# A change to a kernel

A Trainium2 kernel in Tile. Each change is traced through the code before it is run; then its result is given, and at the end why.

## The inputs

From the reference program:

~~~python
D_MODEL = 1024
BATCH = 1
SEQ = 256
DEPTH = 1
D_MIX = D_MODEL
HEAD_DIM = 64
NSA_HEADS = 8
NSA_KV_HEADS = 2
NSA_WIDTH = NSA_HEADS * HEAD_DIM
KV_W = NSA_KV_HEADS * HEAD_DIM
CONV_GROUPS = 8
CONV_WIDTH = D_MIX - NSA_WIDTH
CONV_K = 3
CMP_BLK = 32
CMP_STRIDE = 16
SEL_BLK = 64
SEL_TOPN = 8
WINDOW = 512
Q_BLK = 64
FORCE_SCORE = 1e4
REL_BUCKETS = 32
REL_MAX_DIST = 128
PEER_HEADS = 8
PEER_NKEYS = 128
PEER_EXPERTS = PEER_NKEYS * PEER_NKEYS
PEER_QDIM = 128
PEER_TOPK = 16
PEER_CHUNK = 128
EPS = 1e-6
IN_SIZES = (NSA_WIDTH, KV_W, KV_W, KV_W, KV_W, KV_W, KV_W, NSA_HEADS * 3,
            CONV_WIDTH, CONV_WIDTH, CONV_WIDTH)
IN_COLS = sum(IN_SIZES)
SPLIT_POINTS = tuple(int(v) for v in np.cumsum(IN_SIZES)[:-1])
ATT_HEADS = 8
ATT_HEAD_DIM = 128
ATT_WIDTH = ATT_HEADS * ATT_HEAD_DIM
MOBA_BLOCK = 256
MOBA_TOPK = 3
Q_CHUNK = 128
ROPE_THETA = 500000.0
ROPE_DIM = ATT_HEAD_DIM // 4
GDN_HEADS = 8
GDN_KDIM = 128
GDN_VDIM = 128
GDN_KWIDTH = GDN_HEADS * GDN_KDIM
def setup_inputs(seed=0):
    out = dict(first_inputs(seed))
    for name, value in second_inputs(seed + 1).items():
        if name != "x":
            out[name + "_2"] = value
    return out
def setup_inputs(seed=0):
    import zlib
    import numpy as np
    out = dict(_drawn_inputs(seed))
    spreads = {}
    factors = {'ln_ffn_g': 2.837, 'cmp_pe_k': 8.0, 'norm_attn_g': 3.153, 'norm_conv_g': 3.226}
    for name, (base, spread) in spreads.items():
        noise = np.random.default_rng([zlib.crc32(name.encode()), seed]).standard_normal(out[name].shape)
        drawn = base * np.exp(spread * noise) if base else spread * noise
        out[name] = __import__('jax').numpy.asarray(drawn.astype(out[name].dtype))
    for name, factor in factors.items():
        out[name] = (out[name] * factor).astype(out[name].dtype)
    return out
~~~

## The kernel

This version passes the check below. Parts that the changes do not touch are left out, as marked.

~~~python
import numpy as np
from contextlib import ExitStack
import concourse.bass as bass
import concourse.tile as tile
from concourse import mybir
from concourse._compat import with_exitstack
F32 = mybir.dt.float32
F32R = mybir.dt.float32r
F16 = mybir.dt.float16
I32 = mybir.dt.int32
U32 = mybir.dt.uint32
AF = mybir.ActivationFunctionType
ALU = mybir.AluOpType
AX = mybir.AxisListType
PSUM = bass.MemoryType.PSUM
EPS = 1e-6
NEG = -1e30
class Loads:
    def __init__(self, eng, pool, order, ahead, tag):
        self.eng, self.pool, self.order, self.n, self.tag = eng, pool, order, ahead, tag
        self.loaded = self.used = 0
        self.t = {}
    def fill(self):
        while self.loaded < min(self.used + self.n, len(self.order)):
            t = self.pool.tile([128, 1024], F32, tag=self.tag, name=self.tag)
            self.eng.dma_start(t, self.order[self.loaded])
            self.t[self.loaded] = t
            self.loaded += 1
    def next(self):
        self.fill()
        t = self.t.pop(self.used)
        self.used += 1
        return t
class Splits:
    def __init__(self, nc, loads, pool, ahead):
        self.nc, self.loads, self.pool, self.n = nc, loads, pool, ahead
        self.eng = nc.vector
        self.cut = self.used = 0
        self.hl = {}
        self.part = None
    def upper(self, n=3):
        if self.part is None and self.cut < min(self.used + n, len(self.loads.order)):
            t = self.loads.next()
            h = self.pool.tile([128, 1024], F32R, tag="wh", name="wh")
            self.nc.scalar.copy(h, t)
            self.part = t, h
    def fill(self, n=None):
        n = self.n if n is None else n
        while self.cut < min(self.used + n, len(self.loads.order)):
            self.upper(n)
            t, h = self.part
            l = self.pool.tile([128, 1024], F32R, tag="wl", name="wl")
            self.eng.tensor_tensor(l, t, h.bitcast(F32), op=ALU.subtract)
            self.hl[self.cut] = (h, l)
            self.cut += 1
            self.part = None
            self.loads.fill()
    def take(self, n):
        self.fill(n)
        r = [self.hl.pop(self.used + i) for i in range(n)]
        self.used += n
        return r
    def next(self):
        self.fill(1)
        r = self.hl.pop(self.used)
        self.used += 1
        self.fill()
        return r
class Robin:
    def __init__(self, width):
        self.active, self.queue, self.width = [], [], width
    def add(self, gen):
        self.queue.append(gen)
    def step(self):
        if self.queue and len(self.active) < self.width:
            self.active.append(self.queue.pop(0))
        for g in list(self.active):
            try:
                next(g)
            except StopIteration:
                self.active.remove(g)
        return bool(self.active or self.queue)
    def drain(self):
        while self.step():
            pass
# ... lines 86 to 94 left out
def tile_block(ctx, tc, a, VEC, out):
    nc = tc.nc
    V, S, P, T = nc.vector, nc.scalar, nc.gpsimd, nc.tensor
    ctx.enter_context(tc.manual_schedule())
    const = ctx.enter_context(tc.tile_pool(reuse_waits="tile", name="const", bufs=1))
    raw = ctx.enter_context(tc.tile_pool(reuse_waits="tile", name="raw", bufs=4))
    spl = ctx.enter_context(tc.tile_pool(reuse_waits="tile", name="spl", bufs=3))
    act = ctx.enter_context(tc.tile_pool(reuse_waits="tile", name="act", bufs=1))
    mmp = ctx.enter_context(tc.tile_pool(reuse_waits="tile", name="mmp", bufs=2, space=PSUM))
# ... lines 104 to 106 left out
    def vc(name, i=0, n=None):
        b, o, w = VEC[name]
        return blobs[b][:, o + i:o + i + (w - i if n is None else n)]
    cn = vc
# ... lines 111 to 114 left out
    hH = act.tile([128, 8, 256], F32R, name="hH")
    hL = act.tile([128, 8, 256], F32R, name="hL")
    modT = const.tile([128, 48], F32, name="modT")
    w1 = Loads(nc.sync, raw, [a["w1"][i] for i in range(a["w1"].shape[0])], 4, "raw")
    ws = Splits(nc, w1, spl, 2)
    ph1 = ExitStack()
    nsa = ph1.enter_context(tc.tile_pool(reuse_waits="tile", name="nsa", bufs=1))
    n2 = ph1.enter_context(tc.tile_pool(reuse_waits="tile", name="n2", bufs=2))
    mp = ExitStack()
    modp = mp.enter_context(tc.tile_pool(reuse_waits="tile", name="modp", bufs=1))
    modr = mp.enter_context(tc.tile_pool(reuse_waits="tile", name="modr", bufs=6))
# ... lines 126 to 129 left out
    w1.n = 1
    w1.fill()
    ordr = [u for k in range(8) for u in (8 + k, k)] + list(range(16, 48))
    m1 = Loads(nc.sync, modr, [a["wmod"][i] for i in ordr], 6, "mod")
    m1.fill()
    cb_ = modp.tile([128, 1024], F32, name="cb_")
    for i in range(2):
        ps = mmp.tile([128, 512], F32, tag="mm", name="cps_")
        T.matmul(ps, lhsT=ones[0:1], rhs=crow[:, 512 * i:512 * i + 512], start=True, stop=True)
        S.activation(cb_[:, 512 * i:512 * i + 512], ps, AF.Silu)
    def rstd_bc(parts, n, name, pool=n2):
        ps = mmp.tile([128, 256], F32, tag="mm", name="ss")
# ... lines 142 to 144 left out
        S.activation(r, ps, AF.Sqrt, bias=epst, scale=1.0 / n)
        V.reciprocal(r, r)
        return r
    def mod_col():
        if m1.used == 48:
            return
        u = ordr[m1.used]
        t = m1.next()
        V.tensor_tensor_reduce(t, t, cb_, 1.0, 0.0, ALU.mult, ALU.add, modT[:, u:u + 1])
        m1.fill()
# ... lines 155 to 161 left out
    cw1 = nsa.tile([128, 2, 32, 64], F32, name="cw1")
    bias = nsa.tile([128, 8, 256], F32, name="bias")
    S.activation(sq, xT, AF.Square)
    V.tensor_scalar(b1p, vc("bmod", 8, 8), 1.0, None, op0=ALU.add)
    rs = rstd_bc([sq[:, k] for k in range(8)], 1024, "rs")
    for k in range(8):
        P.tensor_tensor(xr[:, k], xT[:, k], rs, op=ALU.mult)
    ws.eng = P
    for k in range(8):
        mod_col()
        V.tensor_scalar(A1[:, k:k + 1], modT[:, 8 + k:9 + k], b1p[:, k:k + 1], vc("lnmix", k, 1), op0=ALU.add, op1=ALU.mult)
        mod_col()
        V.tensor_tensor(modT[:, k:k + 1], modT[:, k:k + 1], vc("bmod", k, 1), op=ALU.add)
        t = n2.tile([128, 256], F32, tag="aff", name="aff")
# ... lines 176 to 187 stand in the diff
                f()
    def unit_T(parts=None):
        H, L = ws.next()
        ps = mmp.tile([128, 256], F32, tag="mm", name="pj")
        split3(nc, ps, [((H[:, 128 * k:128 * k + 128], L[:, 128 * k:128 * k + 128]), x) for k, x in enumerate(parts or h_parts)], half_way)
        return ps
    def units_T(outs, parts):
        hl = ws.take(len(outs))
        for k, (xh, xl) in enumerate(parts):
            for ps, (H, L) in zip(outs, hl):
                wh, wl = H[:, 128 * k:128 * k + 128], L[:, 128 * k:128 * k + 128]
                T.matmul(ps, lhsT=wh, rhs=xh, start=(k == 0), stop=False)
                T.matmul(ps, lhsT=wh, rhs=xl, start=False, stop=False)
                T.matmul(ps, lhsT=wl, rhs=xh, start=False, stop=(k == 7))
    h_parts = [(hH[:, k], hL[:, k]) for k in range(8)]
    kcT = nsa.tile([128, 2, 256], F32, name="kcT")
    kall = nsa.tile([128, 528], F32, name="kall")
    V.memset(kall, 0.0)
    qT = nsa.tile([128, 4, 256], F32, name="qT")
    vN = nsa.tile([128, 2, 256], F32, name="vN")
    gT = nsa.tile([24, 256], F32, name="gT")
    gN = nsa.tile([128, 2, 24], F32, name="gN")
    zc = nsa.tile([128, 4, 258], F32, name="zc")
    V.memset(zc, 0.0)
    oc = nsa.tile([128, 4, 256], F32, name="oc")
# ... lines 213 to 226 stand in the diff
            for tt in range(2):
                s = slice(128 * tt, 128 * tt + 128)
                for kk in range(4):
                    k = 4 * u + kk
                    cs = slice(256 * kk, 256 * kk + 256)
# ... lines 232 to 249 stand in the diff
            yield
            V.tensor_tensor(zc[:, i, 2:258], unit_T(), ccs, op=ALU.mult)
            yield
            y = n2.tile([128, 256], F32, tag="y", name="y")
            w = lambda j: vc("convw", 3 * i + j, 1)
            V.tensor_scalar(y, zc[:, i, 2:258], w(2), None, op0=ALU.mult)
            V.scalar_tensor_tensor(y, zc[:, i, 1:257], w(1), y, ALU.mult, ALU.add)
            V.scalar_tensor_tensor(y, zc[:, i, 0:256], w(0), y, ALU.mult, ALU.add)
            V.tensor_tensor(oc[:, i], unit_T(), y, op=ALU.mult)
            yield
    kcmp = kall[:, 512:528]
    PcT = nsa.tile([128, 2, 128], F32, name="PcT")
    Vbd = nsa.tile([128, 4, 128], F32, name="Vbd")
    vrep = nsa.tile([16, 128], F32, name="vrep")
    V.memset(vrep, 0.0)
    def compress():
        for i, (w2, pe) in enumerate((("wk2", "pek"), ("wv2", "pev"))):
            blk = n2.tile([128, 32, 15], F32, tag="blk", name="blk")
            src = kcT[:, i]
            win = bass.AP(tensor=src.tensor, offset=src.offset, ap=[src.ap[0], [1, 32], [16, 15]])
            V.tensor_tensor(blk, win, vc(pe).unsqueeze(2).to_broadcast([128, 32, 15]), op=ALU.add)
            yield
            ps = [px.tile([128, 16], F32, tag=t, name="cps") for t in ("t", "o")]
            for l in range(32):
                for g in range(2):
                    T.matmul(ps[g][64 * g:64 * g + 64, 0:15], lhsT=cw1[64 * g:64 * g + 64, i, l], rhs=blk[64 * g:64 * g + 64, l],
# ... lines 276 to 278 left out
            gl = n2.tile([128, 16], F32, tag="gl", name="gl")
# ... lines 280 to 282 left out
            if i == 0:
                p2 = px.tile([128, 16], F32, tag="t", name="cp2")
                T.matmul(p2[:, 0:15], lhsT=vc(w2), rhs=gl[:, 0:15], start=True, stop=True)
                yield
                V.tensor_copy(kcmp[:, 0:15], p2[:, 0:15])
            else:
                p2 = px.tile([16, 128], F32, tag="t", name="cp3")
                T.matmul(p2[0:15], lhsT=gl[:, 0:15], rhs=vc(w2), start=True, stop=True)
                yield
                V.tensor_copy(vrep[0:15], p2[0:15])
                p3 = px.tile([128, 128], F32, tag="t", name="cp4")
                T.matmul(p3, lhsT=cn("rep")[0:16], rhs=vrep, start=True, stop=True)
                yield
                V.tensor_tensor(Vbd, cn("hm").rearrange("p (m c) -> p m c", m=4), p3.unsqueeze(1).to_broadcast([128, 4, 128]), op=ALU.mult)
    def cmp_attn():
        for tt in range(2):
            ps = [px.tile([128, 4, 16], F32, tag="t", name="sc") for _ in range(2)]
            for h in range(8):
                p0 = 64 * (h // 4)
                T.matmul(ps[h // 4][:, h % 4], lhsT=qT[p0:p0 + 64, h % 4, 128 * tt:128 * tt + 128], rhs=kcmp[p0:p0 + 64],
                         start=True, stop=True)
            yield
            e = n2.tile([128, 8, 16], F32, tag="ce", name="ce")
            m = n2.tile([128, 8, 1], F32, tag="cm", name="cm")
            for g in range(2):
                V.tensor_tensor(e[:, 4 * g:4 * g + 4], ps[g], vc("cbias", 128 * tt + 64 * g, 64).rearrange("p (h n) -> p h n", h=4), op=ALU.add)
            V.tensor_reduce(m, e, axis=AX.X, op=ALU.max)
            V.tensor_tensor(e, e, m.to_broadcast([128, 8, 16]), op=ALU.subtract)
            S.activation(e, e, AF.Exp)
            yield
            V.tensor_reduce(m, e, axis=AX.X, op=ALU.add)
            V.reciprocal(m, m)
            V.scalar_tensor_tensor(m, gN[:, tt].rearrange("p (h b) -> p h b", b=3)[:, :, 0:1], cn("rowm")[:, tt:tt + 1], m, ALU.mult, ALU.mult)
            V.tensor_tensor(e, e, m.to_broadcast([128, 8, 16]), op=ALU.mult)
            pt = px.tile([128, 128], F32, tag="t", name="ct")
            T.transpose(pt, e.rearrange("p h n -> p (h n)"), cn("ident"))
            yield
            S.copy(PcT[:, tt], pt)
    ops = {}
    def head(h):
        m, g = h % 4, h // 4
        p0 = 64 * g
        s1 = px.tile([128, 512], F32, tag="s1", name="s1", bufs=1)
        s0 = px.tile([128, 256], F32, tag="s0", name="s0", bufs=1)
        ks = kall[p0:p0 + 64, 0:512]
        T.matmul(s1, lhsT=qT[p0:p0 + 64, m, 128:256], rhs=ks, start=True, stop=True)
        T.matmul(s0, lhsT=qT[p0:p0 + 64, m, 0:128], rhs=ks.rearrange("p (b k) -> p b k", b=2)[:, :, 0:128], start=True, stop=True)
        yield
        e1 = n2.tile([128, 2, 256], F32, tag="e1", name="e1")
        e0 = n2.tile([128, 2, 128], F32, tag="e0", name="e0")
        mx = n2.tile([128, 4], F32, tag="mx", name="mx")
        sm = n2.tile([128, 4], F32, tag="sm", name="sm")
        for b in range(2):
            V.tensor_tensor_reduce(e0[:, b], s0[:, 128 * b:128 * b + 128], bias[:, h, 128:256], 1.0, NEG, ALU.add, ALU.max, mx[:, b:b + 1])
            V.tensor_tensor_reduce(e1[:, b], s1[:, 256 * b:256 * b + 256], bias[:, h], 1.0, NEG, ALU.add, ALU.max, mx[:, 2 + b:3 + b])
        V.tensor_scalar(mx, mx, -1.0, None, op0=ALU.mult)
        yield
        for b in range(2):
            S.activation(e0[:, b], e0[:, b], AF.Exp, bias=mx[:, b:b + 1], accum_out=sm[:, b:b + 1])
            S.activation(e1[:, b], e1[:, b], AF.Exp, bias=mx[:, 2 + b:3 + b], accum_out=sm[:, 2 + b:3 + b])
        yield
        V.reciprocal(sm, sm)
        V.tensor_tensor(sm.rearrange("p (t b) -> p t b", t=2), sm.rearrange("p (t b) -> p t b", t=2), gN[:, :, 3 * h + 1:3 * h + 3], op=ALU.mult)
# ... lines 346 to 349 left out
        t0 = px.tile([128, 2, 256], F32, tag="t", name="t0")
        t1 = px.tile([128, 2, 128], F32, tag="t", name="t1")
        for b in range(2):
            T.transpose(t0[:, b, 0:128], e0[:, b], cn("ident"))
            T.transpose(t0[:, b, 128:256], e1[:, b, 0:128], cn("ident"))
            T.transpose(t1[:, b], e1[:, b, 128:256], cn("ident"))
        yield
        p0t = n2.tile([128, 2, 256], F32, tag="p0", name="p0t")
        p1t = n2.tile([128, 2, 128], F32, tag="p1", name="p1t")
        S.copy(p0t, t0)
        V.tensor_copy(p1t, t1)
        yield
        if g == 0:
            ops[m] = px.tile([128, 256], F32, tag="o", name="ops")
            T.matmul(ops[m], lhsT=Vbd[:, m], rhs=PcT.rearrange("p t k -> p (t k)"), start=True, stop=False, skip_group_check=True)
        o = ops[m]
        for b in range(2):
            vs = lambda kt: vN[:, kt, 128 * b + 64 * g:128 * b + 64 * g + 64]
            last = (b == 1 and g == 1)
            T.matmul(o[p0:p0 + 64], lhsT=vs(0), rhs=p0t[:, b], start=False, stop=False, skip_group_check=True)
            T.matmul(o[p0:p0 + 64, 128:256], lhsT=vs(1), rhs=p1t[:, b], start=False, stop=last, skip_group_check=True)
        yield
        if g == 1:
            S.copy(oa[:, m], ops.pop(m))
    mix = {}
    heads_done = []
# ... lines 376 to 384 stand in the diff
        S.activation(dum, epst, AF.Sqrt)
        sqm = n2.tile([128, 4, 256], F32, tag="sqm", name="sqm", bufs=1)
        S.activation(sqm, oa, AF.Square)
        yield
        ps = px.tile([128, 256], F32, tag="t", name="ss")
        for k in range(4):
            T.matmul(ps, lhsT=ones, rhs=sqm[:, k], start=(k == 0), stop=(k == 3))
        yield
        r = n2.tile([128, 256], F32, tag="rs", name="rs")
        S.activation(r, ps, AF.Sqrt, bias=epst, scale=1.0 / 512)
        yield
        V.reciprocal(r, r)
        ahl = nsa.tile([128, 2, 4, 256], F32R, tag="xr", name="ahl")
        for k in range(4):
            t = n2.tile([128, 256], F32, tag="aff", name="aff")
            V.scalar_tensor_tensor(t, oa[:, k], vc("nmix", k, 1), r, ALU.mult, ALU.mult)
            S.copy(ahl[:, 0, k], t)
            P.tensor_tensor(ahl[:, 1, k], t, ahl[:, 0, k].bitcast(F32), op=ALU.subtract)
            mix[k] = ahl[:, 0, k], ahl[:, 1, k]
# ... lines 404 to 435 stand in the diff
    V.scalar_tensor_tensor(A2, modT[:, 32:40], 1.0, vc("lnffn"), ALU.add, ALU.mult)
    ps = px.tile([128, 256], F32, tag="s1", name="ss", bufs=1)
    for i in range(4):
# ... lines 439 to 462 stand in the diff
    T.matmul(ss2, lhsT=ones, rhs=sq2[:, 7], start=False, stop=True)
    rs2 = n2.tile([128, 256], F32, tag="rs", name="rs2")
    S.activation(rs2, ss2, AF.Sqrt, bias=epst, scale=1.0 / 1024)
    V.reciprocal(rs2, rs2)
    prev = None
    for k in range(9):
        if k < 8:
            t = n2.tile([128, 256], F32, tag="aff", name="aff")
            V.scalar_tensor_tensor(t, xT[:, k], A2[:, k:k + 1], rs2, ALU.mult, ALU.mult)
            S.activation(hH[:, k], t, AF.Identity, bias=modT[:, 24 + k:25 + k])
        if prev is not None:
            V.scalar_tensor_tensor(hL[:, k - 1], prev, modT[:, 23 + k:24 + k], hH[:, k - 1].bitcast(F32), ALU.add, ALU.subtract)
        prev = t
    q2 = [mmp.tile([128, 256], F32, tag="mm", name="pj") for _ in range(2)]
    units_T(q2, h_parts)
# ... lines 478 to 489 left out
    actp = pe_.enter_context(tc.tile_pool(reuse_waits="tile", name="actp", bufs=NA + 1))
# ... lines 491 to 493 left out
    gps = pe_.enter_context(tc.tile_pool(reuse_waits="tile", name="gps", bufs=2, space=PSUM))
# ... lines 495 to 498 left out
    V.tensor_copy(iota2, cn("iota").unsqueeze(2).to_broadcast([128, 128, 2]))
# ... lines 500 to 503 left out
    pk = [actp.tile([128, 2, 128], F32, tag="act", name="pk") for _ in range(4)]
    qp = [actp.tile([128, 256], F32, tag="act", name="qp") for _ in range(8)]
    for i in range(4):
        nc.sync.dma_start(pk[i], a["pk"][:, 256 * i:256 * i + 256].rearrange("p (h k) -> p h k", h=2))
    pu = [a["pu"][j] for j in range(NK)]
    pv = [a["pv"][j] for j in range(NK)]
    seq = []
    for half in range(2):
        j0 = half * HALF
        ahead = NA if half else HALF
        seq += [("u", j0 + j) for j in range(ahead)]
        seq.append(("g", half))
        for j in range(HALF):
            seq.append(("v", j0 + j))
            if ahead + j < HALF:
                seq.append(("u", j0 + ahead + j))
    ul = Loads(nc.sync, raw, [pu[j] if k == "u" else pv[j] for k, j in seq if k != "g"], 4, "raw")
# ... lines 521 to 529 stand in the diff
        for p in range(2):
            for hh in range(2):
                ps = rps.tile([128, 4, 128], F32, tag=f"sc{p}{hh}", name="rsc")
                for h4 in range(4):
                    h = 4 * hh + h4
                    T.matmul(ps[:, h4], lhsT=qp[h][64 * p:64 * p + 64, ts_], rhs=pk[h // 2][64 * p:64 * p + 64, h % 2], start=True, stop=True)
                    scs[tt, h, p] = ps[:, h4]
    def top16(chains, n):
        wks = [rp2.tile([128, n], F32, tag="wk", name="wk") for _ in chains]
        for (s, v, x) in chains:
            V.max(v[:, 0:8], s)
        for (s, v, x) in chains:
            V.max_index(x[:, 0:8], v[:, 0:8], s)
# ... lines 543 to 548 left out
    def routing(tt):
# ... lines 550 to 578 left out
        V.tensor_tensor(gt, tv, tv[:, :, 0:1].to_broadcast([128, 8, 16]), op=ALU.subtract)
# ... lines 580 to 582 left out
        for h in range(8):
            eq = rp2.tile([128, 16, NC], F32, tag="eq", name="eq")
            V.tensor_tensor(eq, cn("iota")[:, 0:NC].unsqueeze(1).to_broadcast([128, 16, NC]),
                            txf[:, h].unsqueeze(2).to_broadcast([128, 16, NC]), op=ALU.is_equal)
            P.tensor_tensor(eq, eq, ce[:, h].unsqueeze(1).to_broadcast([128, 16, NC]), op=ALU.mult)
            if h == 0:
                S.activation(gt, gt, AF.Exp)
            eqs.append(eq)
            yield 0.9, 1.85
            if h:
                V.tensor_reduce(ev[:, h - 1], eqs.pop(0), axis=AX.X, op=ALU.add)
                yield 0.9, 0.0
        V.tensor_reduce(sm, gt, axis=AX.X, op=ALU.add)
        V.reciprocal(sm, sm)
        V.tensor_tensor(gt, gt, sm.to_broadcast([128, 8, 16]), op=ALU.mult)
        yield 0.6, 0.0
        V.tensor_reduce(ev[:, 7], eqs.pop(0), axis=AX.X, op=ALU.add)
# ... lines 600 to 602 left out
        pg = gps.tile([128, 128], F32, tag="g", name="pg")
        T.transpose(pe, ev.rearrange("p h k -> p (h k)"), cn("ident"))
        T.transpose(pg, gt.rearrange("p h k -> p (h k)"), cn("ident"))
# ... lines 606 to 613 left out
        V.tensor_scalar(r1, pg, GS, None, op0=ALU.mult)
        V.tensor_copy(gB[:, 0, ts_], r1)
        V.tensor_tensor(gB[:, 1, ts_], r1, gB[:, 0, ts_], op=ALU.subtract)
        yield 1.0, 0.0
    def gates(half, tt):
        built = made = None
        for b in range(18):
            if made is not None:
                S.activation(G[:, :, made[1]:made[1] + 8], made[0].rearrange("p t j -> p j t"), AF.Copy, scale=1.0 / GS)
# ... lines 623 to 643 left out
    def aux0():
        scores(0)
        yield 0.1, 0.0
        for tt in range(2):
            yield from routing(tt)
            yield from gates(0, tt)
    def aux1():
        for tt in range(2):
            yield from gates(1, tt)
# ... lines 653 to 657 left out
    def parts(j):
# ... lines 659 to 661 left out
        S.copy(wh, w)
        V.tensor_tensor(wl, w, wh.bitcast(F32), op=ALU.subtract)
# ... lines 664 to 666 left out
    def run_aux():
        while state["aux"] is not None and clk["dve"] < clk["pe"] + SLACK:
# ... lines 669 to 681 left out
    def pick():
        now = clk["pe"]
        if state["aux"] is not None and max(clk["pool"], now) + 2.35 <= now + AHEAD:
            clk["pool"] = max(clk["pool"], now) + 2.35
            return P
# ... lines 687 to 689 left out
    for kind, j in seq:
        if kind == "u":
            us.eng = pick()
            H, L = us.next()
            ps = mmp.tile([128, 256], F32, tag="mm", name="au")
            split3(nc, ps, [((H[:, 128 * k:128 * k + 128], L[:, 128 * k:128 * k + 128]), x) for k, x in enumerate(h_parts)], mid_aux)
# ... lines 696 to 705 left out
        elif kind == "g":
            for _ in state["aux"] or ():
# ... lines 708 to 714 left out
        else:
            us.eng = V
# ... lines 717 to 728 left out
            H, L = us.next()
            first, last = j == 0, j == NK - 1
            for k in range(8):
                o = po[k // 2][:, k % 2]
                ks = slice(128 * k, 128 * k + 128)
                T.matmul(o, lhsT=H[:, ks], rhs=wh, start=(first and k % 2 == 0), stop=False, skip_group_check=True)
                T.matmul(o, lhsT=H[:, ks], rhs=wl, start=False, stop=False, skip_group_check=True)
                T.matmul(o, lhsT=L[:, ks], rhs=wh, start=False, stop=last, skip_group_check=True)
# ... lines 737 to 750 left out
    ws = Splits(nc, w2l, spl, 2)
    ws.fill()
    wpre = b2.tile([128, 8], F32, name="wpre")
    V.tensor_tensor(wpre, vc("lnfin"), vc("pre2"), op=ALU.mult)
    V.tensor_scalar(vc("convw2"), vc("convw2"), 0.5, None, op0=ALU.mult)
# ... lines 756 to 758 left out
    sA = mmp.tile([128, 256], F32, tag="mm", name="sA")
    sB = mmp.tile([128, 256], F32, tag="mm", name="sB")
    for k in range(8):
# ... lines 762 to 764 left out
        S.activation(q2, xT[:, k], AF.Square, scale=vc("lnfin", k, 1))
        S.activation(q1, xT[:, k], AF.Square)
        T.matmul(sB, lhsT=ones, rhs=q2, start=(k == 0), stop=(k == 7))
        T.matmul(sA, lhsT=ones, rhs=q1, start=(k == 0), stop=(k == 7))
    ou.close()
    qs = ctx.enter_context(tc.tile_pool(reuse_waits="tile", name="qs", bufs=2, space=PSUM))
# ... lines 771 to 773 left out
    V.tensor_tensor(r12, r12, sB, op=ALU.add)
    S.activation(r12, r12, AF.Sqrt, scale=1.0 / 1024)
    S.activation(r1, sA, AF.Sqrt, bias=epst, scale=1.0 / 1024)
    S.activation(dum, epst, AF.Tanh)
    V.reciprocal(r12, r12)
    recip1 = lambda: V.reciprocal(r1, r1)
    for k in range(8):
        t = nmp.tile([128, 256], F32, tag="aff", name="aff")
        V.scalar_tensor_tensor(t, xT[:, k], wpre[:, k:k + 1], r12, ALU.mult, ALU.mult)
        S.copy(hH[:, k], t)
        (P if k % 3 == 2 else V).tensor_tensor(hL[:, k], t, hH[:, k].bitcast(F32), op=ALU.subtract)
# ... lines 785 to 802 left out
    for i, r0 in enumerate((0, 32, 64)):
        P.tensor_copy(sel[:, 8 * i:8 * i + 8], cn("ident")[:, r0:r0 + 8].unsqueeze(2).to_broadcast([128, 8, 128]))
# ... lines 805 to 813 left out
    V.tensor_copy(bT, unit_T()[0:64])
    def decay():
        S.activation(x_, bT[0:8], AF.Identity, bias=vc("adt", 1, 1)[0:8])
        S.activation(u_, x_, AF.Abs)
        S.activation(u_, u_, AF.Exp, scale=-1.0)
        yield
        S.activation(bT[32:64], bT[32:64], AF.Tanh, scale=0.5)
        S.activation(ea, vc("adt", 0, 1)[0:8], AF.Exp)
        yield
        V.tensor_scalar(bT[32:64], bT[32:64], 0.5, 0.5, op0=ALU.mult, op1=ALU.add)
        V.tensor_scalar(z_, u_, 2.0, None, op0=ALU.add)
# ... lines 825 to 827 left out
        V.tensor_tensor(z_, z_, u_, op=ALU.mult)
        V.tensor_tensor(z2, z_, z_, op=ALU.mult)
# ... lines 830 to 836 left out
        V.tensor_scalar(x_, x_, 0.0, None, op0=ALU.max)
# ... lines 838 to 841 left out
        for tt in range(2):
# ... lines 843 to 845 left out
    def conv_unit(ch):
        ps = unit_T()
        w = lambda j: vc("convw2", 4 * ch + j, 1)
        y = w3.tile([128, 256], F32, tag="y", name="y", bufs=3)
        S.activation(y, ps, AF.Copy, scale=w(3))
# ... lines 851 to 853 left out
        ws.upper()
        return y
    late = []
    def silu(dst, y):
        th = w3.tile([128, 256], F32, tag="th", name="th")
        S.activation(th, y, AF.Tanh)
        V.scalar_tensor_tensor(dst, th, 1.0, y, ALU.add, ALU.mult)
    def sum_sq(h, i, z):
        q1 = w3.tile([128, 256], F32, tag="q1", name="q1", bufs=3)
        S.activation(q1, kq[h][:, i], AF.Square)
        late.append(lambda: T.matmul(ssq, lhsT=vc(z, 8 - h, 128), rhs=q1, start=(h == 0 and i == 0), stop=(h == 7 and i == 1)))
    rr_ = sp.tile([128, 256], F32, name="rr_")
    def key_rows():
        S.activation(rr_, ssq, AF.Sqrt, bias=epst)
# ... lines 868 to 871 left out
        S.copy(RH, R)
        V.tensor_tensor(RL, R, RH.bitcast(F32), op=ALU.subtract)
        yield
        yield
        for tt in range(2):
            s = slice(128 * tt, 128 * tt + 128)
            pt = qs.tile([128, 192], F32, tag="c", name="pt2")
            T.transpose(pt[:, 0:128], R[:, s], cn("ident"))
            T.transpose(pt[:, 128:160], bT[32:64, s], cn("ident")[32:64, 32:64])
            V.tensor_copy(RC[:, tt], pt[:, 0:128])
            V.tensor_copy(bC[:, tt], pt[:, 128:160])
        yield
    def gdn_head(h):
        gb = qs.tile([128, 256], F32, tag="a", name="gb")
        rb = qs.tile([128, 2, 256], F32, tag="b", name="rb")
        s1 = qs.tile([128, 2, 128], F32, tag="a", name="gs1")
# ... lines 888 to 891 left out
        T.matmul(s1, lhsT=kq[h][:, 0, 128:256], rhs=kq[h][:, :, 128:256], start=True, stop=True)
        T.matmul(s0, lhsT=kq[h][:, 0, 0:128], rhs=kq[h], start=True, stop=True)
# ... lines 894 to 906 left out
        for c, src, tt in ((0, s0[:, :, 0:128], 0), (1, s1, 1), (2, s0[:, :, 128:256], 0)):
# ... lines 908 to 911 left out
    def v_head(h, vt):
        pt = qs.tile([128, 2, 128], F32, tag="a", name="vt")
        for tt in range(2):
# ... lines 915 to 924 left out
    def invert():
# ... lines 926 to 935 left out
        for _ in range(4):
# ... lines 937 to 950 left out
        for _ in range(4):
            yield
        def blocks(l, q):
            cl = iv["w"].tile([128, 2, 2, 128], F32, tag="cl", name="cl")
            for i in range(2):
                P.tensor_tensor(cl[:, i], MA[:, 2 * q + i, 0, 0:256].rearrange("p (t d) -> p t d", t=2),
                                vc("lv", 128 * l, 128).unsqueeze(1).to_broadcast([128, 2, 128]), op=ALU.mult)
            return cl
        nxt = blocks(0, 0)
        for l in range(3):
            for q in range(4):
# ... lines 962 to 970 left out
                S.copy(xs, px_)
# ... lines 972 to 976 left out
                if l < 2:
# ... lines 978 to 981 left out
                    V.tensor_tensor(Tm[:, hs], Tm[:, hs], pt_, op=ALU.subtract)
                V.tensor_tensor(Um[:, hs], Um[:, hs], pu_, op=ALU.subtract)
                yield
    def gdn_out(h):
        uu = iv["w"].tile([128, 2, 128], F32, tag="uu", name="uu", bufs=3)
        p1 = qs.tile([128, 128], F32, tag="a", name="p1")
        T.matmul(p1, lhsT=Um[:, h, 0], rhs=bv[:, h, 0], start=True, stop=True)
        yield
        S.copy(uu[:, 0], p1)
        yield
        p2 = qs.tile([128, 128], F32, tag="b", name="p2")
        T.matmul(p2, lhsT=MA[:, h, 0, 256:384], rhs=uu[:, 0], start=True, stop=True)
        yield
        V.tensor_tensor(bv[:, h, 1], bv[:, h, 1], p2, op=ALU.subtract)
        yield
        p3 = qs.tile([128, 128], F32, tag="a", name="p3")
        T.matmul(p3, lhsT=Um[:, h, 1], rhs=bv[:, h, 1], start=True, stop=True)
        yield
        S.copy(uu[:, 1], p3)
# ... lines 1001 to 1006 left out
        S.copy(bv[:, h], po_)
        for tt in range(2):
# ... lines 1009 to 1011 left out
    def norm_b(h):
        if h == 0:
            S.activation(gss, gss, AF.Sqrt, bias=epst, scale=1.0 / 128)
            S.activation(dum, epst, AF.Tanh)
            V.reciprocal(gss, gss)
        for tt in range(2):
            V.tensor_scalar(bv[:, h, tt], bv[:, h, tt], gss[:, 2 * h + tt:2 * h + tt + 1], None, op0=ALU.mult)
        yield
        pt = qs.tile([128, 256], F32, tag="c", name="gt2")
        for tt in range(2):
            T.transpose(pt[:, 128 * tt:128 * tt + 128], bv[:, h, tt], cn("ident"))
        yield
        V.scalar_tensor_tensor(zb[:, h], pt, vc("gnw"), zb[:, h], ALU.mult, ALU.mult)
        yield
        yield from two_part((hH, hL), zb, [h])
    def rope():
        prev = None
        for g in range(4):
            for x in (qa, ka):
# ... lines 1031 to 1033 left out
                for t, o in ((xs_, 0), (sw, 256)):
                    P.tensor_tensor(t, t, vc("rope", o, 256)[0:32].unsqueeze(1).to_broadcast([32, 2, 256]), op=ALU.mult)
                if prev is not None:
                    V.tensor_tensor(prev[0], prev[0], prev[1], op=ALU.add)
                    if x is qa:
                        roped.append(g - 1)
                prev = (xs_, sw)
                yield
        V.tensor_tensor(prev[0], prev[0], prev[1], op=ALU.add)
        roped.append(3)
# ... lines 1044 to 1046 left out
    def att_head(h):
        while len(roped) <= h // 2:
# ... lines 1049 to 1055 left out
        V.tensor_tensor_reduce(e[:, 0:128], s[:, 0:128], cn("mq"), 1.0, NEG, ALU.add, ALU.max, mx[:, 0:1])
        V.tensor_tensor(e[:, 256:384], s[:, 256:384], cn("mq"), op=ALU.add)
        V.tensor_copy(e[:, 128:256], s[:, 128:256])
        V.tensor_reduce(mx[:, 1:2], e[:, 128:384], axis=AX.X, op=ALU.max)
        V.tensor_scalar(mx[:, 0:2], mx[:, 0:2], -sc2, None, op0=ALU.mult)
        yield
        S.activation(e[:, 0:128], e[:, 0:128], AF.Exp, bias=mx[:, 0:1], scale=sc2, accum_out=mx[:, 2:3])
        S.activation(e[:, 128:384], e[:, 128:384], AF.Exp, bias=mx[:, 1:2], scale=sc2, accum_out=mx[:, 3:4])
# ... lines 1064 to 1068 left out
        pt = qs.tile([128, 384], F32, tag="c", name="ap")
        for i in range(3):
            T.transpose(pt[:, 128 * i:128 * i + 128], e[:, 128 * i:128 * i + 128], cn("ident"))
        yield
        pT = iv["a"].tile([128, 384], F32, tag="apT", name="apT")
        S.copy(pT, pt)
        yield
        while len(gated_) <= h:
            yield
        o = qs.tile([128, 256], F32, tag="c", name="ao")
        T.matmul(o, lhsT=va[:, 0, 128 * h:128 * h + 128], rhs=pT[:, 0:256], start=True, stop=False)
# ... lines 1080 to 1082 left out
    def two_part(dst, src, hs):
        for h in hs:
            S.activation(dst[0][:, h], src[:, h], AF.Copy, scale=0.5)
            V.scalar_tensor_tensor(dst[1][:, h], src[:, h], 0.5, dst[0][:, h].bitcast(F32), ALU.mult, ALU.subtract)
            yield
    def silu_gate(z):
        ps = unit_T()
        t = w3.tile([128, 256], F32, tag="th", name="th")
        S.activation(t, ps, AF.Tanh, scale=0.5)
        V.scalar_tensor_tensor(z, t, 1.0, ps, ALU.add, ALU.mult)
        ws.upper()
    gd, at, misc = Robin(1), Robin(1), Robin(1)
    pace = [(0, 0, 0), (1, 1, 1)]
    def slot(i=1):
        for r, n in zip((gd, at, misc), pace[i]):
            for _ in range(n):
                r.step()
    hooks.append(lambda: slot(0))
    marks.clear()
    marks.add(4)
# ... lines 1103 to 1105 left out
    for n in range(18):
        if n < 16:
            h, i = n // 2, n % 2
            ws.eng = V if n % 3 == 2 or n < 4 else P
            y = conv_unit(8 * (1 - i) + h)
        else:
            S.copy(qa[:, n - 16], unit_T())
# ... lines 1113 to 1123 left out
    misc.drain()
    P.memset(TU, 0.0)
    for h in range(2, 8):
        S.copy(qa[:, h], unit_T())
        ws.upper()
# ... lines 1129 to 1137 left out
    for h in range(8):
        S.copy(ka[:, h], unit_T())
        ws.upper()
        slot()
    gd.drain()
# ... lines 1143 to 1146 left out
    ws.eng = V
    for n in range(2):
        ps = [mmp.tile([128, 512], F32, tag="mm", name="pva") for _ in range(2)]
        for u in range(4):
            H, L = ws.next()
            for tt in range(2):
                s = slice(128 * tt, 128 * tt + 128)
                for kk in range(2):
                    k = 2 * u + kk
                    cs = slice(512 * kk, 512 * kk + 512)
                    T.matmul(ps[tt], lhsT=hH[:, k, s], rhs=H[:, cs], start=(k == 0), stop=False)
                    T.matmul(ps[tt], lhsT=hH[:, k, s], rhs=L[:, cs], start=False, stop=False)
                    T.matmul(ps[tt], lhsT=hL[:, k, s], rhs=H[:, cs], start=False, stop=(k == 7))
                if tt == 0:
                    half_way(4)
            ws.upper()
            slot()
        for tt in range(2):
            S.copy(va[:, tt, 512 * n:512 * n + 512], ps[tt])
    at.width = 3
# ... lines 1167 to 1185 left out
    for h in range(8):
        silu_gate(za[:, h])
        gated_.append(h)
# ... lines 1189 to 1192 left out
    at.drain()
    gd.drain()
# ... lines 1195 to 1198 left out
    at.width = 1
    at.add(two_part((aH, aL), za, range(8)))
    gd.width = 3
    for h in range(8):
        gd.add(gdn_out(h))
    def first_out():
        for k in range(8):
            V.scalar_tensor_tensor(xT[:, k], xT[:, k], vc("lnfin", k, 1), r1, ALU.mult, ALU.mult)
# ... lines 1207 to 1209 left out
    for g in (ga_, gb_):
        for h in range(8):
            S.activation(g[:, h], unit_T(), AF.Tanh, scale=0.5)
            ws.upper()
            slot()
    at.drain()
    gd.drain()
    def branch(xh, xl):
        H, L = ws.next()
        ps = mmp.tile([128, 256], F32, tag="mm", name="br")
        split3(nc, ps, [((H[:, 128 * k:128 * k + 128], L[:, 128 * k:128 * k + 128]), (xh[:, k], xl[:, k])) for k in range(8)], half_way)
        return ps
    gd.width = 2
# ... lines 1223 to 1225 left out
    for k in range(8):
        V.scalar_tensor_tensor(ga_[:, k], ga_[:, k], 1.0, branch(aH, aL), ALU.add, ALU.mult)
        ws.upper()
        slot()
    gd.drain()
# ... lines 1231 to 1233 left out
    def transposed():
        for k in range(8):
            pt = qs.tile([128, 2, 128], F32, tag="c", name="xt")
            for tt in range(2):
                T.transpose(pt[:, tt], xT[:, k, 128 * tt:128 * tt + 128], cn("ident"))
            yield
            S.copy(x3n[:, :, 128 * k:128 * k + 128], pt)
# ... lines 1241 to 1247 left out
    for k in range(8):
        t = w3.tile([128, 256], F32, tag="y", name="ob", bufs=3)
        V.scalar_tensor_tensor(t, gb_[:, k], 1.0, branch(hH, hL), ALU.add, ALU.mult)
        V.tensor_tensor(t, t, ga_[:, k], op=ALU.add)
        ws.upper()
        S.activation(mH[:, k], t, AF.Copy, scale=0.5)
        V.scalar_tensor_tensor(mL[:, k], t, 0.5, mH[:, k].bitcast(F32), ALU.mult, ALU.subtract)
        slot()
    at.drain()
# ... lines 1257 to 1260 left out
    for n in range(2):
        pf = [qs.tile([128, 512], F32, tag="ab"[n], name="pf") for _ in range(2)]
        ns = slice(512 * n, 512 * n + 512)
        for u in range(4):
            H, L = ws.next()
# ... lines 1266 to 1273 left out
        for tt in range(2):
# ... lines 1275 to 1278 left out
    for tt in range(2):
        r = rf[:, tt:tt + 1]
        V.tensor_tensor(r, st[:, tt, 0:1], st[:, tt, 1:2], op=ALU.add)
        S.activation(r, r, AF.Sqrt, bias=epst, scale=1.0 / 1024)
# ... lines 1283 to 1287 left out
def _t_unit(w, cols):
    k = w.shape[0] // 128
    n = len(cols)
    u = w[:, cols].reshape(k, 128, n).transpose(1, 0, 2)
    if n < 128:
        u = np.concatenate([u, np.zeros((128, k, 128 - n), w.dtype)], axis=2)
    return u.reshape(128, k * 128)
def _n_units(w, c0, n):
    k = w.shape[0] // 128
    per = 1024 // n
    u = w[:, c0:c0 + n].reshape(k // per, per, 128, n).transpose(0, 2, 1, 3)
    return [u[i].reshape(128, 1024) for i in range(k // per)]
# ... lines 1300 to 1307 left out
def _vec(blob, parts):
    off = 0
    for name, a in parts:
        VEC[name] = (blob, off, a.shape[1])
        off += a.shape[1]
    return np.concatenate([a.astype(np.float32, copy=False) for _, a in parts], axis=1)
def layout(inp):
    g = {k: np.asarray(v) for k, v in inp.items()}
    f32 = np.float32
    L = {}
    x = g["x"][0]
    L["xT"] = x.T.reshape(8, 128, 256).transpose(1, 0, 2).reshape(128, 2048)
    L["c"] = g["c"]
    L["wmod"] = g["w_mod"][0].T.reshape(48, 128, 1024)
# ... lines 1322 to 1333 stand in the diff
    wo = g["w_out"][0]
    perm = np.concatenate([np.concatenate([r(64 * m, 64 * m + 64), r(64 * (m + 4), 64 * (m + 4) + 64)]) for m in range(4)]
                          + [r(512, 1024)])
    wo = wo[perm]
    units += [_t_unit(wo, r(128 * i, 128 * i + 128)) for i in range(8)]
    wq = g["peer_wq"][0]
    units += [_t_unit(wq, r(128 * i, 128 * i + 128)) for i in range(8)]
    L["w1"] = np.stack(units)
    u = g["peer_u"][0].reshape(128, 128, 8, 128)
    L["pu"] = u.transpose(1, 3, 2, 0).reshape(128, 128, 1024)
    L["pv"] = g["peer_v"][0].reshape(128, 128, 1024).transpose(1, 0, 2)
    w2 = g["w_in_2"][0]
    bd2 = np.zeros((1024, 128), f32)
    bd2[:, 0:8] = w2[:, 8200:8208]
    bd2[:, 32:40] = w2[:, 8192:8200]
    units = [_t_unit(bd2, r(128))]
    def tu(base, i):
        return _t_unit(w2, r(base + 128 * i, base + 128 * i + 128))
    for i in range(8):
        units += [tu(5120, i), tu(4096, i)]
    for base in (0, 1024):
        units += [tu(base, i) for i in range(8)]
    units += _n_units(w2, 2048, 512) + _n_units(w2, 2560, 512)
    for base in (6144, 3072, 7168, 8208, 9232):
        units += [tu(base, i) for i in range(8)]
    for n in ("w_branch_a_2", "w_branch_b_2"):
        units += [_t_unit(g[n][0], r(128 * i, 128 * i + 128)) for i in range(8)]
    units += _n_units(g["w_out_2"][0], 0, 512) + _n_units(g["w_out_2"][0], 512, 512)
    L["w2"] = np.stack(units)
# ... lines 1363 to 1365 left out
    def cw1(a):
        t = a.reshape(32, 64, 64).transpose(1, 0, 2).reshape(64, 2048)
        return np.concatenate([t, t], axis=0)
    L["cw1"] = np.stack([cw1(g["cmp_wk1"][0]), cw1(g["cmp_wv1"][0])])
# ... lines 1370 to 1372 left out
    def pe(a):
        return np.concatenate([a.T, a.T], axis=0)
# ... lines 1375 to 1379 left out
    L["rbias"] = rb.reshape(128, 2048)
# ... lines 1381 to 1386 left out
    pg = np.concatenate([g["norm_attn_g"][0][perm[:512]], g["norm_conv_g"][0]])
    parts = [
        ("bmod", _col(g["b_mod"][0])), ("lnmix", _col(g["ln_mix_g"][0])), ("lnffn", _col(g["ln_ffn_g"][0])),
        ("nmix", _col(pg)), ("convw", g["conv_w"][0][:, 0].reshape(3, 4, 128).transpose(2, 1, 0).reshape(128, 12)),
# ... lines 1391 to 1402 left out
    parts.append(("adt", al))
    con = [("ident", np.eye(128, dtype=f32)), ("iota", np.broadcast_to(np.arange(128, dtype=f32), (128, 128)))]
# ... lines 1405 to 1408 left out
    for mm in range(4):
        for gg in range(2):
            hm[:, mm, gg] = (hn // 16 == mm + 4 * gg)[:, None]
# ... lines 1412 to 1429 left out
    rope[0:32, 0:256] = np.concatenate([cos, cos])
    rope[0:32, 256:512] = np.concatenate([-sin, sin])
    L["blk2"] = _vec("blk2", [("mk", mk), ("mq", mq), ("zk", zk), ("zq", zq), ("lv", np.concatenate(lv, axis=1)), ("rope", rope)])
    return {k: np.ascontiguousarray(v) for k, v in L.items()}
def kernel(**inputs):
    import concourse.bacc as _bacc
    from concourse.bass_utils import run_bass_kernel_spmd as _run
# ... lines 1437 to 1444 left out
~~~

## The check

Each version is built for the chip and then run in the instruction-level simulator with its race detector on. The run must end, and the outputs must be finite and agree with the reference within bounds. A version can fail by a data race, a semaphore race, a deadlock, NaN or inf, wrong values, a read of memory that it has not written, or a refusal by the build. The simulator fills memory that was never written with NaN and refuses most reads of bytes that still belong to an earlier tile. Tile gives a tile its slot at its first write; tiles of one tag take their slots in the order in which the code first writes them, while other ready work may be reordered; a deadlock over slots is found when the kernel is built. The race detector takes semaphore waits and drains, with what follows from them, as order. Queue order serves between TensorE's matmuls and transposes, except in the row-tile case below; on another engine it does not order a compute instruction's write after an earlier compute instruction's read, whatever the distance. It also counts as data races, when nothing orders them, two engines on one PSUM bank and 32-partition quadrant, reads included; two matmuls from different row tiles of one tiling mode into one bank and quadrant; and two Pool instructions in which different Q7 cores both read or both write the same 16 partitions, the cores being counted from each operand's start partition. A wait on an engine's compute instruction covers its earlier compute instructions. Most reads of SBUF or PSUM bytes last written under another tensor's name are refused, padding included.

## Change 1, to the kernel above

~~~diff
--- before.py
+++ after.py
@@ -176,12 +176,12 @@
         V.tensor_scalar(t, xr[:, k], A1[:, k:k + 1], modT[:, k:k + 1], op0=ALU.mult, op1=ALU.add)
         S.copy(hH[:, k], t)
         (V if k == 7 else P).tensor_tensor(hL[:, k], t, hH[:, k].bitcast(F32), op=ALU.subtract)
-        if k in (1, 3):
-            w1.n += 1
-            ws.fill(w1.n)
+        if k == 3:
+            w1.n = 2
+            ws.fill(2)
     w1.n = 4
     ws.eng = P
-    hooks, marks = [], {2, 4, 6}
+    hooks, marks = [], {3, 7}
     def half_way(i):
         if i in marks:
             for f in hooks:
@@ -213,14 +213,24 @@
     oa = nsa.tile([128, 4, 256], F32, name="oa")
     px = ph1.enter_context(tc.tile_pool(reuse_waits="tile", name="px", bufs=2, space=PSUM))
     def proj():
-        o3 = [mmp.tile([128, 256], F32, tag="mm", name="pj") for _ in range(2)] + [px.tile([128, 256], F32, tag="o", name="pj")]
-        units_T(o3, h_parts)
+        o2 = [mmp.tile([128, 256], F32, tag="mm", name="pj") for _ in range(2)]
+        units_T(o2, h_parts)
         for i in range(2):
-            S.copy(kcT[:, i], o3[i])
-        S.copy(kall[:, 0:256], o3[2])
-        yield "kc"
-        S.copy(kall[:, 256:512], unit_T())
-        yield
+            S.copy(kcT[:, i], o2[i])
+        yield
+        S.activation(gT, unit_T()[0:24], AF.Tanh, scale=0.5)
+        yield
+        for m in range(4):
+            S.activation(qT[:, m], unit_T(), AF.Copy, scale=0.125)
+            if m == 0:
+                for tt in range(2):
+                    pt = px.tile([128, 24], F32, tag="s1", name="pg", bufs=1)
+                    T.transpose(pt, gT[:, 128 * tt:128 * tt + 128], cn("ident")[0:24, 0:24])
+                    V.tensor_scalar(gN[:, tt], pt, 0.5, 0.5, op0=ALU.mult, op1=ALU.add)
+            yield
+        for i in range(2):
+            S.copy(kall[:, 256 * i:256 * i + 256], unit_T())
+            yield
         ps = [px.tile([128, 256], F32, tag=t, name="pv", bufs=1) for t in ("s1", "s0")]
         for u in range(2):
             H, L = ws.next()
@@ -232,18 +242,11 @@
                     T.matmul(ps[tt], lhsT=hH[:, k, s], rhs=H[:, cs], start=(k == 0), stop=False)
                     T.matmul(ps[tt], lhsT=hH[:, k, s], rhs=L[:, cs], start=False, stop=False)
                     T.matmul(ps[tt], lhsT=hL[:, k, s], rhs=H[:, cs], start=False, stop=(k == 7))
-            yield
-        for tt in range(2):
-            S.copy(vN[:, tt], ps[tt])
-        S.activation(gT, unit_T()[0:24], AF.Tanh, scale=0.5)
-        yield
-        for tt in range(2):
-            pt = px.tile([128, 24], F32, tag="t", name="pg")
-            T.transpose(pt, gT[:, 128 * tt:128 * tt + 128], cn("ident")[0:24, 0:24])
-            V.tensor_scalar(gN[:, tt], pt, 0.5, 0.5, op0=ALU.mult, op1=ALU.add)
-        for m in range(4):
-            S.activation(qT[:, m], unit_T(), AF.Copy, scale=0.125)
-            yield "q" if m == 3 else None
+                half_way(3 + 4 * tt)
+            if u == 1:
+                for tt in range(2):
+                    S.copy(vN[:, tt], ps[tt])
+            yield
         for i in range(4):
             ccs = n2.tile([128, 256], F32, tag="cc", name="cc")
             S.copy(ccs, unit_T())
@@ -376,9 +379,6 @@
     def counted(g):
         yield from g
         heads_done.append(1)
-    def then_wide(g):
-        yield from g
-        rr.width = 3
     def norm_attn():
         while len(heads_done) < 8:
             yield
@@ -404,32 +404,33 @@
             yield
     dum = const.tile([128, 1], F32, name="dum")
     rr = Robin(1)
-    hooks.append(rr.step)
-    n = 0
-    for tag in proj():
-        n += 1
+    def beside():
+        rr.step()
+        if units[0] > 1 and m1.used < min(40, 16 + 2 * units[0]):
+            mod_col()
+    units = [0]
+    hooks.append(beside)
+    for _ in proj():
+        units[0] += 1
+        n = units[0]
         if n == 1:
             nc.sync.dma_start(nsav, a["nsav"])
-        if n in (2, 4):
-            nc.sync.dma_start(cw1[:, n // 2 - 1], a["cw1"][n // 2 - 1])
-        if n == 3:
+            for i in range(2):
+                nc.sync.dma_start(cw1[:, i], a["cw1"][i])
+            nc.sync.dma_start(bias, a["rbias"])
             rr.add(compress())
-        if n == 6:
-            nc.sync.dma_start(bias, a["rbias"])
-        if tag == "q":
-            rr.add(then_wide(cmp_attn()))
+            rr.add(cmp_attn())
+        if n == 10:
+            rr.drain()
+            rr.width = 3
             for m in range(4):
                 rr.add(counted(head(m)))
                 rr.add(counted(head(m + 4)))
             rr.add(norm_attn())
-        if n > 7:
-            mod_col()
-            mod_col()
-    rr.drain()
+    while len(heads_done) < 8:
+        rr.step()
     hooks.clear()
-    while m1.used < 40:
-        mod_col()
-    sqc = n2.tile([128, 4, 256], F32, tag="sqm", name="sqc", bufs=1)
+    sqc = n2.tile([128, 4, 256], F32, tag="sqc", name="sqc", bufs=1)
     for i in range(4):
         S.activation(sqc[:, i], oc[:, i], AF.Square)
     V.tensor_tensor(modT[:, 16:40], modT[:, 16:40], vc("bmod", 16, 24), op=ALU.add)
@@ -439,24 +440,25 @@
         T.matmul(ps, lhsT=ones, rhs=sqc[:, i], start=(i == 0), stop=(i == 3))
     r = n2.tile([128, 256], F32, tag="rs", name="rs")
     S.activation(r, ps, AF.Sqrt, bias=epst, scale=1.0 / 512)
+    rr.drain()
     V.reciprocal(r, r)
     for k in range(4, 8):
         t = n2.tile([128, 256], F32, tag="aff", name="aff")
         V.scalar_tensor_tensor(t, oc[:, k - 4], vc("nmix", k, 1), r, ALU.mult, ALU.mult)
         S.copy(hH[:, k], t)
-        P.tensor_tensor(hL[:, k], t, hH[:, k].bitcast(F32), op=ALU.subtract)
+        V.tensor_tensor(hL[:, k], t, hH[:, k].bitcast(F32), op=ALU.subtract)
         mix[k] = hH[:, k], hL[:, k]
     sq2 = nsa.tile([128, 8, 256], F32, tag="sq", name="sq2")
     ss2 = px.tile([128, 256], F32, tag="s0", name="ss2", bufs=1)
     mixed = [mix[k] for k in range(8)]
-    o3 = [mmp.tile([128, 256], F32, tag="mm", name="pj") for _ in range(2)] + [px.tile([128, 256], F32, tag="o", name="pj")]
-    units_T(o3, mixed)
+    o2 = [mmp.tile([128, 256], F32, tag="mm", name="pj") for _ in range(2)]
+    units_T(o2, mixed)
     for k in range(8):
-        ps = o3[k] if k < 3 else unit_T(mixed)
+        ps = o2[k] if k < 2 else unit_T(mixed)
         V.scalar_tensor_tensor(xT[:, k], ps, modT[:, 16 + k:17 + k], xT[:, k], ALU.mult, ALU.add)
         S.activation(sq2[:, k], xT[:, k], AF.Square)
-        if k > 2:
-            for i in {3: range(3)}.get(k, [k - 1]):
+        if k > 1:
+            for i in {2: range(2)}.get(k, [k - 1]):
                 T.matmul(ss2, lhsT=ones, rhs=sq2[:, i], start=(i == 0), stop=False)
         mod_col()
     V.tensor_tensor(modT[:, 40:48], modT[:, 40:48], vc("bmod", 40, 8), op=ALU.add)
@@ -521,9 +523,14 @@
     us = Splits(nc, ul, spl, 2)
     for h in range(2):
         S.copy(qp[h], q2[h])
+    us.eng = V
     for h in range(2, 8):
-        S.copy(qp[h], unit_T())
-    ul.fill()
+        if h == 7:
+            us.fill(1)
+        ps = unit_T()
+        if h == 7:
+            us.fill(2)
+        S.copy(qp[h], ps)
     scs = {}
     def scores(tt):
         ts_ = slice(128 * tt, 128 * tt + 128)
@@ -1322,12 +1329,13 @@
     w = g["w_in"][0]
     r = np.arange
     o = dict(q=0, kc=512, vc=640, ks=768, vs=896, kw=1024, vw=1152, gt=1280, cb=1304, cc=1816, ch=2328)
-    units = [_t_unit(w, r(o[n], o[n] + 128)) for n in ("kc", "vc", "ks", "kw")]
-    vsvw = np.concatenate([w[:, o["vs"]:o["vs"] + 128], w[:, o["vw"]:o["vw"] + 128]], axis=1)
-    units += _n_units(vsvw, 0, 256)
+    units = [_t_unit(w, r(o[n], o[n] + 128)) for n in ("kc", "vc")]
     units.append(_t_unit(w, r(o["gt"], o["gt"] + 24)))
     for m in range(4):
         units.append(_t_unit(w, np.concatenate([r(64 * m, 64 * m + 64), r(64 * (m + 4), 64 * (m + 4) + 64)])))
+    units += [_t_unit(w, r(o[n], o[n] + 128)) for n in ("ks", "kw")]
+    vsvw = np.concatenate([w[:, o["vs"]:o["vs"] + 128], w[:, o["vw"]:o["vw"] + 128]], axis=1)
+    units += _n_units(vsvw, 0, 256)
     for i in range(4):
         for n in ("cc", "ch", "cb"):
             units.append(_t_unit(w, r(o[n] + 128 * i, o[n] + 128 * i + 128)))
~~~

### Trace

1. Hunks in order.
 - Hunk 1 (176): early `ws.fill` now happens once, at k==3 with depth 2; `marks` becomes {3, 7}. Touches `raw`, and `spl` tags `wh`/`wl`.
 - Hunk 2 (213): `proj` takes two units instead of three, then gate, q, ks, kw. `pg` moves to `px` tag `s1`.
 - Hunk 3 (232): `half_way(3 + 4 * tt)` inside the vs/vw unit; the `vN` copies come at u==1.
 - Hunk 4 (376): `then_wide` goes.
 - Hunk 5 (404): hook `beside`, earlier DMAs, `rr.drain()` at n==10, the `while m1.used < 40` loop removed, `sqc` gets its own tag.
 - Hunk 6 (439): `rr.drain()` after the Sqrt; `hL` on V; two-unit output projection; `ss2` indices.
 - Hunk 7 (521): `us.fill(1)`/`us.fill(2)` around the last query unit.
 - Hunk 8 (1322): order of the `w1` units.

2. Unit order. The layout is now kc, vc, gt, q×4, ks, kw, vsvw×2, then cc/ch/cb ×4: 2+1+4+2+2 = 11 before the conv units, as before. `proj` consumes take(2), gate, four q, two `kall`, two pv, then `ccs`, `zc`, `oc`. `kall[:, 0:256]` gets ks and 256:512 gets kw, as in the removed lines. Output: take 2 + 6 units = 8; query: 2 + 6 = 8. The order agrees.

3. Split slots: can a fourth `wh` be needed while three have uncoded readers? At k==3, `w1.n = 2; ws.fill(2)` cuts units 0 and 1 and loads at most four raw tiles. `take(2)` finds both cut, and `units_T` codes their matmuls. The gate's `next()` cuts unit 2 into slot 3, pops it, then `self.fill()` cuts units 3 and 4 into slots 1 and 2, whose readers are coded. Each later unit likewise holds current plus two. `spl` has bufs=3, so this closes.

4. PSUM. `mm` 2, `t` 2, `o` 2, `s1` 1, `s0` 1 = 8 banks, unchanged. Two `pg` tiles share the one `s1` slot: the second transpose waits for V's read of the first, which waits only for the first transpose. Then `pv` takes `s1` and `s0`. During those groups the stepped generators are `compress` and `cmp_attn`, on `t` and `o` only. `S.copy(vN[:, tt], ps[tt])` is coded before the yield making n=10, and heads, which want `s1`/`s0`, are added after it. No cycle.

5. Does `cmp_attn` get coded before its inputs exist? `rr` has width 1 and gets `compress` then `cmp_attn` at n==1. From there two hooks per unit give steps 1–2 in the gate, 3–10 in q 0..3, with `qT[:, 3]` written after step 10; steps 11–12 fall in the first `kall` unit. `cmp_attn` starts on the step after `compress` ends, so `compress` must last ten steps, i.e. nine yields. Printed yields: two for i=0, three for i=1. Lines 276–278 and 280–282 are left out and run for both i; two yields among them per i would give nine. The printed lines do not settle this count. A shorter `compress` would make the `qT[p0:p0 + 64, h % 4, ...]` matmul read bytes not yet written. A generator spreading 64 matmuls per i plausibly yields that often, so the risk stays open but moderate. `gN`, written at m==0 after step 4, is needed only in the third segment.

6. Inputs of `compress`. `kcT` is copied before the first yield. The `nsav` and both `cw1` DMAs are issued at n==1 before `rr.add(compress())`. `kall` and `vrep` memsets precede. At n==10 `rr.drain()` finishes `PcT`, `Vbd` and `kcmp` before any head is added; `bias`, loaded at n==1, also precedes. This closes.

7. Are `modT` columns 16..39 all made with the loop gone? `m1.used` starts at 16; `beside` adds one per hook when `units[0] > 1`, up to 16+2·units. Unit with units=2: limit 20, two hooks, used 18. units=3: 20. units=8 and 9 (the vs/vw units, hooks 3 and 7): 30, 32. units=13: 40. Conv units run to units=21, so 40 is reached with slack. This assumes `split3` calls its hook at index 7 as at 3; its body is left out. With eight indexed parts and marks tested inside `half_way`, that is the natural form. Then eight `mod_col` calls in the output loop give 48, before `modT[:, 40:48]` is used.

8. Head phase. `rr.width = 3` is set on an empty robin and one generator is admitted per step, so `head(m)` stays ahead of `head(m + 4)` and `ops[m]` exists. `while len(heads_done) < 8` ends after all `oa` copies; `norm_attn` may be partly run. `sqc` under `sqm` with bufs=1 would now meet a pending `sqm`; the new tag removes that. `ss` on `s1` follows every head's reads. `rs` has two slots: main `r` takes one, `norm_attn`'s `r` the other, once the old `rs` readers are coded. `rr.drain()` precedes `mixed`, so `mix[0..3]` exist.

9. `ss2`. k=2 adds i=0,1 with start at i=0; k=3..7 add 2..6; the later line adds `sq2[:, 7]` with stop. All eight appear once. The two `mm` tiles are read at k=0 and 1, before k=2's `unit_T` writes. `hL` on V reads `t` (V) and `hH` (S) in SBUF at one start partition, legal operands whose dependencies Tile tracks.

10. `us` preload. At h==5 the last two w1 units are cut, so three slots hold units −3, −2, −1. `us.fill(1)` at h==7 takes the slot of −3, whose matmuls are coded; `us.fill(2)` comes after `unit_T()` and takes −2's. Raw tiles of w1 are all split by then. The first `us.next()` cuts a third into −1's slot. `seq` opens with u units, so the data match.

11. Space. `sqc` adds 4 KiB. Visible tiles: raw 16, spl 24, modr 24, `cb_` 4, hH/hL 16, roughly 67 for nsa (with xr and sq at 8 each) and roughly 34 for n2 with `sqc`, about 185 KiB. Blobs, `xT` and `crow` are in left-out lines. The Trainium skill gives about 208 KiB usable. The total cannot be formed exactly; it looks close but not over.

12. Weighing. Slots, banks and order close on printed lines, and column counts under step 7's assumption about `split3`. The riskiest new access is the early `cmp_attn` read of `qT`; its closing count lies partly in left-out lines. Second is the 4 KiB of growth. No printed line shows a failure, so a pass is forecast, with a premature `qT` read the main alternative.

Verdict before the run: it passes the check (chance of passing: 70 in 100).

### Result

The version passed the check.

## Why change 1 passed

A near version deadlocked:

~~~text
DeadlockException: Deadlock detected!
Tile mod_1756 (needed by I-1757, InstDMACopy from kernel.py::26) is waiting for a slot of tag 'mod' (without tag= or offset=, a tile's tag is its name) of pool 'modr' (bufs=6); all of that tag's slots are held by mod_1014, mod_1059, mod_1092, mod_1134, mod_1157, mod_980.
Tile sqc_1645 (needed by I-1646, InstActivation from kernel.py::435) is waiting for a slot of tag 'sqm' of pool 'n2' (bufs=1); all of that tag's slots are held by sqm_1643.
If the tiles on a line above must be live at the same time, raise bufs= for their tag or give some of them another tag.
  line 1449, in kernel: with tile.TileContext(nc) as tc:
~~~

From that version to this one:

~~~diff
--- before.py
+++ after.py
@@ -431,5 +431,5 @@
         rr.step()
     hooks.clear()
-    sqc = n2.tile([128, 4, 256], F32, tag="sqm", name="sqc", bufs=1)
+    sqc = n2.tile([128, 4, 256], F32, tag="sqc", name="sqc", bufs=1)
     for i in range(4):
         S.activation(sqc[:, i], oc[:, i], AF.Square)
~~~

The tightest place is the stretch after `while len(heads_done) < 8:`. That loop can leave `norm_attn` suspended at its yield after `S.activation(sqm, oa, AF.Square)`, with the matmuls that read `sqm` not yet coded. The old code called `rr.drain()` before `sqc`; the change moves the drain below the `sqc` matmuls and the Sqrt.

In the near version `sqc` still shares tag `sqm` with bufs=1. Its first write waits for `sqm_1643` to be released. The releasing matmuls are coded only in the later `rr.drain()`, behind the matmuls on `sqc` in TensorE's program order. Those wait for `sqc`, so the cycle closes. The message names this pair: `sqc_1645` waits while `sqm_1643` holds the slot.

The `mod_1756` line is likely a consequence. Its six slots wait for `mod_col` reductions in the output loop, coded on VectorE behind norm steps that the blocked Squares hold up.

The tag `"sqc"` gives `sqc` its own slot, so both tiles can be live. The rule comes from the message and the code: tiles that must be live together need enough slots of their tag. No program is built from a deadlocked version, so nothing reaches a chip.

The trace in hindsight. The forecast was right. Step 8 decided it: `sqc` under `sqm` with bufs=1 "would now meet a pending `sqm`", though it left the TensorE cycle undrawn. Step 5 left open whether `compress` yields nine times against five printed; the pass shows that `cmp_attn` reads no unwritten `qT`, without printing the count. Step 7 assumed the `split3` hook calls, and step 11 could not total the left-out lines; the build's acceptance settles the space. Six held `mod` tiles fit step 7's 40 used columns, since `m1` loads 6 ahead.

To carry over. When a drain of suspended generators is moved below new writes, check every single-buffer tag those writes share with a tile whose readers the generators have still to code.
